# A change to a kernel

A Trainium2 kernel in raw Bass. Each change is traced through the code before it is run; then its result is given, and at the end why.

## The inputs

From the reference program:

~~~python
D_MODEL = 1024
BATCH = 1
SEQ = 512
DEPTH = 1
GRID_W = 64
CTX_LEN = 256
N_HEADS = 16
Q_RANK = 256
KV_RANK = 128
NOPE_DIM = 64
ROPE_DIM = 32
V_DIM = 64
ROPE_THETA = 10000.0
Q_BLOCK = 128
ATTN_SCALE = (NOPE_DIM + ROPE_DIM) ** -0.5
CONV_CH = D_MODEL
CONV_WIDTH = 31
CONV_HALF = CONV_WIDTH // 2
P_HEADS = 8
N_KEYS = 128
N_EXPERTS = N_KEYS * N_KEYS
P_DK = 256
P_TOPK = 16
P_CHUNK = 128
EPS = 1e-6
OFF_Q = 0
OFF_KV = Q_RANK
OFF_CONV = Q_RANK + KV_RANK + ROPE_DIM
OFF_GATE = OFF_CONV + 2 * CONV_CH
N_IN = OFF_GATE + 2 * D_MODEL
DEPTH_2 = 2
N_MIXERS = 2
N_A = (DEPTH_2 + 1) // 2
N_B = DEPTH_2 // 2
A_HEADS = 16
A_QK_DIM = 64
A_V_DIM = 64
A_KV_RANK = 256
IDX_HEADS = 8
IDX_DIM = 64
TOPK_MAX = 256
A_SPLITS = [A_HEADS * A_QK_DIM,
            A_HEADS * A_QK_DIM + A_KV_RANK,
            A_HEADS * A_QK_DIM + A_KV_RANK + IDX_HEADS * IDX_DIM,
            A_HEADS * A_QK_DIM + A_KV_RANK + IDX_HEADS * IDX_DIM + IDX_DIM]
A_IN = A_SPLITS[-1] + IDX_HEADS
def setup_inputs(seed=0):
    out = dict(first_inputs(seed))
    for name, value in second_inputs(seed + 1).items():
        if name != "x":
            out[name + "_2"] = value
    return out
def setup_inputs(seed=0):
    import zlib
    import numpy as np
    out = dict(_drawn_inputs(seed))
    spreads = {}
    factors = {'ctx': 3.555,
     'norm1_g': 5.769,
     'q_norm_g': 8.0,
     'kv_norm_g': 8.0,
     'conv_b': 6.969,
     'conv_ln_g': 5.741,
     'conv_ln_b': 8.0,
     'ada_b_2': 3.517,
     'a_kv_norm_2': 8.0,
     'b_subln_2': 8.0}
    for name, (base, spread) in spreads.items():
        noise = np.random.default_rng([zlib.crc32(name.encode()), seed]).standard_normal(out[name].shape)
        drawn = base * np.exp(spread * noise) if base else spread * noise
        out[name] = __import__('jax').numpy.asarray(drawn.astype(out[name].dtype))
    for name, factor in factors.items():
        out[name] = (out[name] * factor).astype(out[name].dtype)
    return out
~~~

## The kernel

This version passes the check below. Parts that the changes do not touch are left out, as marked.

~~~python
from contextlib import ExitStack
import numpy as np
import concourse.bass as bass
from concourse import mybir
F32 = mybir.dt.float32
F32R = mybir.dt.float32r
U32 = mybir.dt.uint32
ACT = mybir.ActivationFunctionType
ALU = mybir.AluOpType
AX = mybir.AxisListType
P = 128
D = 1024
KC = D // P
T = 512
# ... lines 15 to 18 left out
PAIRS = HEADS // 2
# ... lines 20 to 25 left out
NS = 128
ND = T - NS
NB = ND // P
GB = ND // 32
GI = GB // 2
# ... lines 31 to 40 left out
IW_SCALE = float(IDX_H) ** -0.5 * 64.0 ** -0.5
# ... lines 42 to 59 left out
R_F = R_G + GI + 1
# ... lines 61 to 69 left out
EARLY = 13 + GI
# ... lines 71 to 120 left out
def build(nc, w_all, w_mods, w_modr, c_rows, x_t, ctx_t, pack, trig, trig_q, sub_keys, rel_bias, bias_hot, b_lambda, w_uv, out):
    gates_dram = nc.dram_tensor("gates_scratch", [16, P, T], F32).ap()
    peer_gate_dram = nc.dram_tensor("peer_gate_scratch", [P, CHUNK_ROUNDS, GB, P], F32).ap()
    act_dram = nc.dram_tensor("act_scratch", [EARLY, P, RING, ND], F32).ap()
# ... lines 125 to 127 left out
    with ExitStack() as ctx:
        def sem(name):
            return ctx.enter_context(nc.semaphore(name))
        base = (nc.sbuf_base + 127) // 128 * 128
        def at(kb, name, shape, dt=F32):
            return nc.alloc_sbuf_tensor_at(name, shape, dt, offset=base + int(kb * 1024))
# ... lines 134 to 148 left out
        ident = at(122.5, "ident", [P, P])
# ... lines 150 to 160 left out
        iota = at(125, "iota", [P, P])
        S = 125.5
# ... lines 163 to 165 left out
        CQL = at(S + 27, "CQL", [P, 2, T], F32R)
        CKH = at(S + 31, "CKH", [P, KEYS], F32R)
        CKL = at(S + 34, "CKL", [P, KEYS], F32R)
        trig_sb = at(S + 37, "trig_sb", [P, T])
        CX = at(S + 39, "CX", [P, KC, TC])
        CH = at(S + 47, "CH", [P, KC, TC], F32R)
        CL = at(S + 55, "CL", [P, KC, TC], F32R)
        cqT = at(S + 63, "cqT", [P, 2, T])
        ckvT = at(S + 67, "ckvT", [P, KEYS])
        sig = [at(S + 70 + 2 * j, f"sig{j}", [P, T]) for j in range(2)]
        QT = [[at(kb + 2 * m, f"QT{x}_{m}", [P, T]) for m in range(2)] for x, kb in enumerate((S + 39, 107))]
        VT = at(S + 43, "VT", [P, KEYS])
        Vk = [at(kb, f"Vk{x}", [P, 6, P]) for x, kb in enumerate((S + 46, 104))]
        trig2 = at(S + 80, "trig2", [P, T])
        mrow = at(S + 47, "mrow", [P, T])
        cvec = at(118, "cvec", [P, 8, 32])
        rinvc = at(S + 79, "rinvc", [P, TC])
        Pm = [at(S + kb, f"Pm{j}", [P, KEYS]) for j, kb in enumerate((49, 52, 67))]
        PT = at(S + 55, "PT", [P, 6, T])
        turn_in = at(S + 37, "turn_in", [P, T])
        head_in = at(86, "head_in", [P, T])
        head_sc = at(102, "head_sc", [P, T])
        Mg = at(S + 17, "Mg", [P, KC, T])
        gate_sb = at(S + 33, "gate_sb", [P, KC, T])
        VH = at(S + 49, "VH", [P, KC, T], F32R)
        VL = at(S + 65, "VL", [P, KC, T], F32R)
        SK = at(S, "SK", [P, 16, P])
        qs = [at(S + 8 + 2 * j, f"qs{j}", [P, T]) for j in range(2)]
        left = at(S + 12, "left", [P, TB, NK])
        cand = at(S + 14, "cand", [P, TB, WIDE + LONG])
        cand2 = at(S + 18, "cand2", [P, TB, WIDE + LONG])
        hit = at(S + 22, "hit", [P, TB, 256])
        top_v = [at(S + 26 + m / 4, f"top_v{m}", [P, TB, TOPK]) for m in range(2)]
        top_i = [at(S + 26.5 + m / 4, f"top_i{m}", [P, TB, TOPK], U32) for m in range(2)]
        top_f = [at(S + 27 + m / 4, f"top_f{m}", [P, TB, TOPK]) for m in range(2)]
        best = at(S + 27.5, "best", [P, TB, TOPK])
        best_i = at(S + 27.75, "best_i", [P, TB, TOPK], U32)
        half_i = [at(S + kb, f"half_i{m}", [P, TB, TOPK], U32) for m, kb in enumerate((28, 28.25, 29.5, 29.75))]
        half_f = [at(S + 28.5 + m / 4, f"half_f{m}", [P, TB, TOPK]) for m in range(2)]
        zsum = at(S + 29, "zsum", [P, TB * PEER_H])
        zmax = at(S + 29.25, "zmax", [P, TB * PEER_H])
        E = [at(S + 76 + 2 * m, f"E{m}", [P, TB, PEER_H, TOPK]) for m in range(3)]
        crow = at(S + 76, "crow", [P, D])
        sc_sb = [at(S + 32 + 2 * g, f"sc_sb{g}", [P, TB, NK]) for g in range(16)]
        act_out = [at(104 + 2 * c, f"act_out{c}", [P, ND]) for c in range(RING)]
        Gs = [at(S + 16 * j, f"Gs{j}", [P, P, 32]) for j in range(2)]
# ... lines 212 to 217 stand in the diff
        WL = [at(S + 25.5 + 3 * j, f"WL{j}", [P, ND], F32R) for j in range(RING)]
        wf = [at(S + 36 + 1.5 * j, f"wf{j}", [P, ND]) for j in range(2)]
        up_act = [at(S + 39 + 1.5 * j, f"up_act{j}", [P, ND]) for j in range(2)]
        xrow = at(S + 42, "xrow", [P, D])
        Y = at(S + 46, "Y", [P, D])
        UV = [at(kb, f"UV{j}", [P, 2 * D]) for j, kb in enumerate((112, 48, S + 50, S + 58, S + 70, 104))]
        Z = [at(S + 4 * b, f"Z{b}", [P, D]) for b in range(NB)]
        crow2 = at(S + 78, "crow2", [P, D])
        crow3 = at(108, "crow3", [P, D])
        crow1 = at(S + 8, "crow1", [P, D])
        pair_i = at(S + 66, "pair_i", [P, NS], U32)
        pair_g = at(S + 66.5, "pair_g", [P, NS])
        pair_s = at(S + 67, "pair_s", [P, NS])
        pair_w = at(S + 67.5, "pair_w", [P, NS])
        pair_a = psum_row
        KVH = at(S, "KVH", [P, 2, T], F32R)
        KVL = at(S + 4, "KVL", [P, 2, T], F32R)
        M = [None] + [at(S + 8 + 2 * b, f"M{b + 1}", [P, T], F32R) for b in range(3)]
        ident_r = at(104, "ident_r", [P, P], F32R)
        kvT = at(S + 14, "kvT", [P, 2, T])
        iqT = at(S + 18, "iqT", [P, 4, T])
        ikT = at(S + 26, "ikT", [P, T])
        iwT = at(S + 28, "iwT", [P, T])
        IW = at(S + 30, "IW", [P, TB, IDX_H])
        top8 = at(S + 30.25, "top8", [P, 4, 8])
        score = [None] + [at(S + 31 + 2 * b, f"score{b + 1}", [P, T]) for b in range(3)]
        hotz = at(S + 38, "hotz", [BUCKETS + 1, BIAS_Z])
        relb = at(S + 40.5, "relb", [BUCKETS + 1, HEADS])
        lb_sb = at(S + 34, "lb_sb", [P, 256])
        brow = at(S + 41, "brow", [HEADS, BIAS_Z])
        Tb = [at(S + 14 + 2 * j, f"Tb{j}", [P, T]) for j in range(4)]
        Qa = at(S + 46, "Qa", [P, PAIRS, T])
        Ka = at(S + 62, "Ka", [P, PAIRS, T])
        Va = [at(kb, f"Va{p}", [P, TB, P]) for p, kb in
              enumerate((S + 22, S + 24, S + 28, 106, 112, 114, 116, 118))]
        q2 = [at(kb, f"q2_{j}", [P, T]) for j, kb in enumerate((S + 22, 106))]
        k2 = [at(kb, f"k2_{j}", [P, T]) for j, kb in enumerate((S + 24, 114))]
        vT2 = at(S + 26, "vT2", [P, T])
        v2 = [at(kb, f"v2_{j}", [P, TB, P]) for j, kb in enumerate((S + 28, 118))]
        ss = [at(S + 30 + 2 * j, f"ss{j}", [P, T]) for j in range(2)]
        P2 = [at(S + kb, f"P2_{j}", [P, T]) for j, kb in enumerate((78, 80, 34, 36))]
        E2 = P2 + ss
        PT2 = [at(kb, f"PT2_{j}", [P, TB, T]) for j, kb in enumerate((S + 38, 48))]
        OH = at(S + 46, "OH", [P, KC, T], F32R)
        OL = at(S + 62, "OL", [P, KC, T], F32R)
        HH = at(S, "HH", [P, 16, T], F32R)
        HL = at(S + 32, "HL", [P, 16, T], F32R)
        Y2 = at(S + 64, "Y2", [P, KC, T])
        ps = ctx.enter_context(nc.psum_tensor("ps", [P, 8, T], F32))
        psf = ps[:].rearrange("p b t -> p (b t)")
        def bank(b, n=T):
            return psf[:, b * T:b * T + n]
        def col(name, k=0, n=1):
            c = _cols[name] + k
            return pk[:, c:c + n]
        consts_in = sem("consts_in")
        x_in, ctx_in = sem("x_in"), sem("ctx_in")
        landed = [sem(f"landed{j}") for j in range(RING)]
        hi_done, lo_done, unit_done = sem("hi_done"), sem("lo_done"), sem("unit_done")
        mod_landed = [sem(f"mod_landed{j}") for j in range(2)]
        up_in = [sem(f"up_in{q}") for q in range(4)]
        mod_rows, mod_copied, mod_ready = sem("mod_rows"), sem("mod_copied"), sem("mod_ready")
        modx_used = sem("modx_used")
        trig_in, ckv_made = sem("trig_in"), sem("ckv_made")
        crow_in, crow_done = sem("crow_in"), sem("crow_done")
        consts_made, cvec_done, cvec_zero = sem("consts_made"), sem("cvec_done"), sem("cvec_zero")
        met = {n: sem(f"met_{n}") for n in ("pe", "act", "dve")}
        sq_done, sq_used, sums_done, root_done, rinv_done = (
            sem("sq_done"), sem("sq_used"), sem("sums_done"), sem("root_done"), sem("rinv_done"))
        norm_t, norm_f, norm_lo = sem("norm_t"), sem("norm_f"), sem("norm_lo")
        centred = sem("centred")
        x_made = sem("x_made")
        in_evac_a, in_evac_d = sem("in_evac_a"), sem("in_evac_d")
        sig_done, glu_done = sem("sig_done"), sem("glu_done")
        gate_free = sem("gate_free")
        gate_out = [sem(f"gate_out{j}") for j in range(2)]
        gen_mm, gen_out = sem("gen_mm"), sem("gen_out")
        s_done, max_done, exp_done, tp_done, tp_evac, pv_done, o_hi, o_lo = (
            sem("s_done"), sem("max_done"), sem("exp_done"), sem("tp_done"),
            sem("tp_evac"), sem("pv_done"), sem("o_hi"), sem("o_lo"))
        tap_done = sem("tap_done")
        rot_done = sem("rot_done")
        head_step = sem("head_step")
        wo_evac, pw_evac, out_evac, m_hi = sem("wo_evac"), sem("pw_evac"), sem("out_evac"), sem("m_hi")
        m_lo = sem("m_lo")
# ... lines 303 to 308 stand in the diff
        up_free = sem("up_free")
        act_saved = [sem(f"act_saved{x}") for x in range(2)]
        act_back = [sem(f"act_back{j}") for j in range(2)]
        w_done, wh_done, wl_done = sem("w_done"), sem("wh_done"), sem("wl_done")
        uv_in = [sem(f"uv_in{j}") for j in range(UV_RING)]
        rows_tp, rows_out = sem("rows_tp"), sem("rows_out")
        tok_done = sem("tok_done")
        dot_done, pair_ready, acc_done = sem("dot_done"), sem("pair_ready"), sem("acc_done")
        ix_evac, iw_tp, ix_mm, ix_relu, ix_add = (
            sem("ix_evac"), sem("iw_tp"), sem("ix_mm"), sem("ix_relu"), sem("ix_add"))
        ix_scored, ix_masked, masks_made = sem("ix_scored"), sem("ix_masked"), sem("masks_made")
        bias_mm, bias_out = sem("bias_mm"), sem("bias_out")
        lam_exp = sem("lam_exp")
        tables_in, relb_made = sem("tables_in"), sem("relb_made")
        out_done = sem("out_done")
        shared = ("q_ev", "k_ev", "v_ev", "vt", "vr", "s", "mx", "ex", "pd", "tp", "te", "pv", "oh", "ol")
        att = [{n: sem(f"{n}_{a}") for n in shared + own}
               for a, own in (("dsa", ("k_mm",)), ("diff", ("osq", "oss", "rt", "ort")))]
        bias_in = [sem(f"bias_in{j}") for j in range(4)]
        mlp = {n: sem(f"{n}_mlp") for n in ("free", "sq", "hh", "hl", "acc")}
        block = ctx.enter_context(nc.Block())
        class Tally(dict):
            def __missing__(self, k):
                return 0
        def meet(e, who, tally):
            tally["meet"] += 1
            e.drain().then_inc(met[who], 1)
            for n in met:
                if n != who:
                    e.wait_ge(met[n], tally["meet"])
        def split_hi(act, r, j):
            act.wait_ge(landed[j], 16 * r + 16)
            if not (isinstance(r, int) and r == 0):
                act.wait_ge(unit_done, RING * r + j + 1 - RING)
            nc.scalar.activation(w_hi[j][:], raw[j][:], ACT.Copy).then_inc(hi_done, 1)
        def split_lo(dve, r, j):
            dve.wait_ge(hi_done, RING * r + j + 1)
            nc.vector.tensor_tensor(w_lo[j][:], raw[j][:], w_hi[j][:].bitcast(F32),
                                    ALU.subtract).then_inc(lo_done, 1)
        def ahead(r, j):
            return (r, j + AHEAD) if j + AHEAD < RING else (r + 1, j + AHEAD - RING)
        def hi_ahead(act, r, j):
            split_hi(act, *ahead(r, j))
        def lo_ahead(dve, r, j):
            split_lo(dve, *ahead(r, j))
        def product(slot, weight_tiles, out_ap, rhs_pairs, start=True, stop=True):
# ... lines 355 to 421 left out
        def act_root(act, tl, n, w, e, b=4):
# ... lines 423 to 425 left out
            nc.scalar.activation(root[:, 0:w], bank(b, w), ACT.Sqrt, bias=eps[:, e:e + 1],
                                 scale=1.0 / (n * P)).then_inc(root_done, 1)
# ... lines 428 to 451 left out
        def act_affine(act, tl, n, w, func, a, b, hi=None, dst=None, k0=0):
            for k in range(k0, k0 + n):
                g = tl["f"]
                act.wait_ge(norm_t, tl["t"] + 1)
                if hi is not None:
                    if tl["lo"] >= 2:
                        act.wait_ge(norm_lo, tl["lo"] - 1)
                    nc.scalar.activation(hi(k), t_sb[g % 2][:, 0:w], func, bias=b(k), scale=a(k))
                    nc.scalar.activation(f_sb[g % 2][:, 0:w], t_sb[g % 2][:, 0:w], func, bias=b(k),
                                         scale=a(k)).then_inc(norm_f, 1)
                    tl["lo"] += 1
                else:
                    nc.scalar.activation(dst(k), t_sb[g % 2][:, 0:w], func, bias=b(k),
                                         scale=a(k)).then_inc(norm_f, 1)
# ... lines 466 to 497 left out
        def unfold4(b, src, used=None):
            for q in range(4):
                ins = nc.tensor.matmul(bank(b)[:, q * P:(q + 1) * P],
                                       ident[:, 32 * q:32 * q + 1].to_broadcast([P, P]), src,
# ... lines 502 to 505 left out
        def pe_turning(b, n):
            for _ in range(n):
                nc.tensor.matmul(bank(b, P), ones[:], ident[:], start=True, stop=True)
# ... lines 509 to 578 left out
        def _(sp):
# ... lines 580 to 601 left out
            sp.dma_start(crow[:], bass.AP(c_rows.tensor, 0, [[0, P], [1, D]])).then_inc(crow_in, 16)
            with sp.Fori(2, R_MLA + 1) as r:
# ... lines 604 to 626 left out
            with sp.Fori(R_PW + 5, R_DSA_IN + 1) as r:
# ... lines 628 to 644 left out
            with sp.Fori(R_DSA_IN + 4, R_MLP1 + 1) as r:
# ... lines 646 to 659 left out
            with sp.Fori(R_DIFF + 2, ROUNDS + 1) as r:
# ... lines 661 to 667 left out
        def _(pool):
# ... lines 669 to 671 left out
            g.memset(ident[:], 0.0)
# ... lines 673 to 675 left out
            g.iota(iota[:], pattern=[[1, P]], base=0, channel_multiplier=0,
                   allow_small_or_imprecise_dtypes=True)
            pool.drain()
            g.affine_select(out=ident[:], in_=ident[:], compare_op=ALU.not_equal, fill=1.0, base=0,
                            pattern=[[-1, P]], channel_multiplier=1).then_inc(consts_made, 1)
            with pool.Fori(0, GI) as i:
                for b in range(2):
                    pool.wait_ge(g_evac, 16 * i + 8 * b + 8)
                    pool.dma_start(peer_gate_dram[:, :, bass.ds(i * 2 + b, 1), :].rearrange("p r b x -> p r (b x)"),
                                   Gs[b][:].rearrange("p (r e) t -> p r (e t)", e=RING)).then_inc(g_out[b], 16)
            def gather(n):
                if n >= UV_RING:
                    pool.wait_ge(acc_done, n + 1 - UV_RING)
                g.indirect_dma_start(UV[n % UV_RING][:], None, w_uv,
                                     bass.IndirectOffsetOnAxis(ap=pair_i[:, n:n + 1], axis=0)).then_inc(
# ... lines 691 to 699 left out
            for b in range(2):
                pool.wait_ge(g_out[b], 16 * GI)
# ... lines 702 to 724 left out
            for a in range(2):
                if a:
                    pool.wait_ge(unit_done, RING * R_DIFF)
                for p in range(PAIRS):
                    for m in range(2):
                        if p >= 2:
                            pool.wait_ge(att[a]["mx"], 8 * (p - 1))
                        src = bass.AP(bias_row_dram, (2 * p + m) * P * BIAS_Z + P - 1,
# ... lines 733 to 751 left out
        def act_post(act, tl, layer, which, k0, final):
# ... lines 753 to 757 left out
            nc.scalar.activation(root[:, 0:P], rinv[:, 2 * P:3 * P], ACT.Sqrt, bias=eps[:, 1:2]).then_inc(root_done, 1)
# ... lines 759 to 774 left out
        def act_sources(act):
# ... lines 776 to 781 left out
            for p in range(PAIRS):
                hi_ahead(act, *unit_at(0, p, 0))
                act.wait_ge(unit_done, unit_count(0, p, 0))
                sc.activation(Qa[:, p, :], bank(4 + p % 2), ACT.Copy, scale=SCALE2).then_inc(A["q_ev"], 1)
# ... lines 786 to 795 left out
        def act_selected(act):
            sc, A = nc.scalar, att[0]
            def exponential(u, m):
                w, x, c = (u % TB + 1) * P, 2 * u + m, (2 * u + m) % 4
                act.wait_ge(A["mx"], x + 1)
                sc.activation(E2[x % 6][:, 0:w], E2[x % 6][:, 0:w], ACT.Exp, bias=nmax[:, c:c + 1], scale=-1.0,
# ... lines 802 to 826 left out
        def act_diff(act):
# ... lines 828 to 831 left out
            def query_out(p):
                act.wait_ge(unit_done, unit_count(1, p, 1))
                sc.activation(q2[p % 2][:], bank(3), ACT.Copy, scale=SCALE2).then_inc(A["q_ev"], 1)
# ... lines 835 to 844 left out
            def exponentials(u):
                w, c = (u % TB + 1) * P, 2 * u % 4
                for m in range(2):
                    e = E2[(2 * u + m) % 6][:, 0:w]
                    act.wait_ge(A["mx"], 2 * u + m + 1)
                    sc.activation(e, e, ACT.Exp, bias=nmax[:, c + m:c + m + 1], scale=-1.0,
# ... lines 851 to 862 left out
            def root_out(p):
                act.wait_ge(A["oss"], p + 1)
                sc.activation(root[:], bank(7), ACT.Sqrt, bias=eps[:, 1:2],
                              scale=1.0 / P).then_inc(A["rt"], 1)
            def head_out(p):
# ... lines 868 to 870 left out
                sc.activation(OH[:, p, :], t_sb[0][:], ACT.Copy, scale=lam[:, 5:6])
                sc.activation(f_sb[0][:], t_sb[0][:], ACT.Copy, scale=lam[:, 5:6]).then_inc(A["ort"], 1)
# ... lines 873 to 880 left out
            for p in range(PAIRS):
                u, more = TB * p, p + 1 < PAIRS
                exponentials(u + 1)
                if more:
# ... lines 885 to 892 left out
                if more:
# ... lines 894 to 898 left out
                if more:
                    query_out(p + 1)
                turned(u + 2)
                if more:
# ... lines 903 to 906 left out
                if more:
                    value_out(p + 1)
                turned(u + 3)
                if more:
# ... lines 911 to 914 left out
        def act_mlp(act, tl, a, r0):
            sc, L = nc.scalar, mlp
            for i in range(2):
                for n in range(16):
# ... lines 919 to 922 left out
                    sc.activation(t_sb[n % 2][:], bank(j), ACT.Relu).then_inc(L["free"], 1)
                    if (a, i, n) == (0, 0, 2):
                        act.dma_start(crow3[:], bass.AP(crow_dram, 0, [[0, P], [1, D]])).then_inc(crow_in, 16)
# ... lines 926 to 934 left out
        def _(act):
# ... lines 936 to 991 left out
            with act.Fori(1, 4) as i:
# ... lines 993 to 997 left out
            with act.Fori(0, 4) as i:
# ... lines 999 to 1007 left out
            def piece_out(p, k, b):
# ... lines 1009 to 1016 left out
                elif k == 2:
                    if p >= 2:
                        act.wait_ge(rot_done, p - 1)
                    ins = sc.activation(turn_in[:], bank(b), ACT.Copy, scale=SCALE1)
                elif k == 3:
                    sc.activation(QT[x][0][0:NOPE], psf[0:NOPE, b * T:b * T + T], ACT.Copy, scale=SCALE1)
                    ins = sc.activation(QT[x][1][0:NOPE], psf[NOPE:P, b * T:b * T + T], ACT.Copy, scale=SCALE1)
# ... lines 1024 to 1032 left out
            def exponential(t):
# ... lines 1034 to 1036 left out
                sc.activation(Pm[t % 3][:], bank(2 * (t % 2), KEYS), ACT.Exp, bias=nmax[:, t % 2:t % 2 + 1],
# ... lines 1038 to 1098 left out
            act.dma_start(crow1[:], bass.AP(c_rows.tensor, D, [[0, P], [1, D]])).then_inc(crow_in, 16)
# ... lines 1100 to 1114 left out
                act.wait_ge(out_evac, n + 1)
                act_squares(act, tl, lambda k: X[:, n, :], 1, T)
            act_root(act, tl, KC, T, 0)
            act_affine(act, tl, KC, T, ACT.Identity, lambda k: gain[:, k, 0:1],
                       lambda k: MODX[:, 8 + k:9 + k], hi=rhk)
            def scores_out(g):
                act.wait_ge(sc_done, g + 1)
                sc.activation(sc_sb[g][:].rearrange("p b k -> p (b k)"), bank(6 + g % 2),
                              ACT.Copy).then_inc(sc_evac, 1)
            def queries_out(i, r):
                for j in range(RING):
                    g = RING * i + j
                    hi_ahead(act, r, j)
                    act.wait_ge(unit_done, RING * r + j + 1)
                    if g >= 2:
                        act.wait_ge(sc_done, g - 1)
                    sc.activation(qs[g % 2][:], bank(4 + g % 2), ACT.Copy).then_inc(q_ready, 1)
                    if g:
                        scores_out(g - 1)
            def act_early(r, n, c, split=True):
                if split:
                    hi_ahead(act, r, c)
                act.wait_ge(unit_done, RING * r + c + 1)
                act.wait_ge(act_saved[c % 2], 32 * n + 16 * (c // 2))
                sc.activation(act_out[c][:], bank(c, ND), ACT.Gelu).then_inc(up_free, 1)
                act.wait_ge(up_free, RING * n + c + 1 + RING)
                act.dma_start(act_dram[n, :, c, :], act_out[c][:]).then_inc(act_saved[c % 2], 16)
            act.drain().then_inc(up_free, RING)
            act.wait_ge(crow_in, 48)
            queries_out(0, R_PQ)
            for i in range(1, 4):
                r = R_PQ + 3 * i - 2
                queries_out(i, r)
                for x in range(2):
                    for c in range(RING):
                        act_early(r + 1 + x, 2 * i - 2 + x, c)
            for x in range(5):
                for c in range(RING):
                    act_early(R_UP + x, 6 + x, c)
                    if x == 0 and c == 0:
                        scores_out(15)
            act.wait_ge(z_ready, 1)
            ev = E[2][:].rearrange("p a b c -> p (a b c)")
            sc.activation(ev, ev, ACT.Exp).then_inc(z_ready, 1)
            for c in range(2):
                act_early(R_UP + 5, 11, c)
            meet(act, "act", tl)
# ... lines 1162 to 1171 stand in the diff
                    act.wait_ge(g_mm, 16 * i + 8 * b + s + 9)
# ... lines 1173 to 1183 stand in the diff
            for c in range(RING):
                act_early(R_G + GI, EARLY - 1, c, c > 0)
            act.wait_ge(rows_tp, 1)
            for x in range(2):
                sc.activation(xrow[:, x * T:x * T + T], bank(4 + x), ACT.Copy).then_inc(rows_out, 1)
            def act_up(n):
                act.wait_ge(unit_done, RING * R_F + UP_AT[n] + 1)
                if n >= 2:
                    act.wait_ge(w_done, n - 1)
                sc.activation(up_act[n % 2][:], bank(n % 2, ND), ACT.Gelu).then_inc(up_free, 1)
            def act_w(n):
                act.wait_ge(w_done, n + 1)
                if n >= RING:
                    act.wait_ge(unit_done, RING * R_F + DOWN_AT[n - RING] + 1)
                sc.activation(WH[n % RING][:], wf[n % 2][:], ACT.Copy).then_inc(wh_done, 1)
            def pair_weight(n):
                act.wait_ge(dot_done, n + 1)
                sc.activation(pair_a[:, n % 4:n % 4 + 1], pair_s[:, n:n + 1], ACT.Gelu).then_inc(pair_ready, 1)
                act.wait_ge(pair_ready, 2 * n + 1)
                sc.activation(pair_w[:, n:n + 1], pair_a[:, n % 4:n % 4 + 1], ACT.Copy,
                              scale=pair_g[:, n:n + 1]).then_inc(pair_ready, 1)
            for i in range(STEPS):
                hi_ahead(act, R_F + i // RING, i % RING)
                if i in DOT_AT:
                    pair_weight(DOT_AT[i])
                if i and ORDER[i - 1][0] == "up":
                    act_up(ORDER[i - 1][1])
                for n in WEIGH_AT.get(i, ()):
                    act_w(n)
            act_root_table(act)
            for h in range(2):
                for b in range(NB):
                    if h * NB + b + 1 < 2 * NB:
                        act.wait_ge(tok_done, h * NB + b + 1)
                    else:
                        act.wait_ge(unit_done, RING * R_DSA_IN)
                    sc.activation(Z[b][:, h * T:h * T + T], bank(2 + h * NB + b), ACT.Copy).then_inc(rows_out, 1)
            for k in range(KC):
                act.wait_ge(x_made, k + 1)
                act_squares(act, tl, lambda x: X[:, k, :], 1, T)
            act_root(act, tl, KC, T, 0, 0)
            act_affine(act, tl, KC, T, ACT.Identity, lambda k: gain[:, k, 0:1],
                       lambda k: MOD2[:, k:k + 1], hi=rhk)
            act.dma_start(hotz[:], bias_hot).then_inc(tables_in, 16)
            act.dma_start(relb[0:BUCKETS, :], rel_bias).then_inc(tables_in, 16)
            for n in range(8):
                hi_ahead(act, R_DSA_IN + n // 4, n % 4)
                act.wait_ge(unit_done, RING * R_DSA_IN + n + 1)
                dst = kvT[:, n, :] if n < 2 else iqT[:, n - 2, :] if n < 6 else ikT[:] if n == 6 else None
                if dst is not None:
                    sc.activation(dst, bank(n), ACT.Copy).then_inc(ix_evac, 1)
                else:
                    sc.activation(iwT[0:IDX_H, :], psf[0:IDX_H, n * T:(n + 1) * T], ACT.Copy,
                                  scale=IW_SCALE).then_inc(ix_evac, 1)
# ... lines 1238 to 1244 left out
            for b in range(1, TB):
# ... lines 1246 to 1248 left out
                for h in range(IDX_H):
# ... lines 1250 to 1254 left out
                    sc.activation(sq[n % 2][:, 0:w], bank(n % 4, w), ACT.Relu).then_inc(ix_relu, 1)
# ... lines 1256 to 1261 left out
            act.dma_start(lb_sb[:], bass.AP(b_lambda.tensor, 0, [[0, P], [1, 256]])).then_inc(tables_in, 16)
# ... lines 1263 to 1268 left out
        def dve_mod(dve, slot, times, at_col, row=crow):
            dve.wait_ge(mod_landed[slot], 16 * times)
            nc.vector.scalar_tensor_tensor(mod_in[slot][:], mod_in[slot][:], 1.0, row[:], ALU.mult, ALU.mult,
                                           accum_out=at_col).then_inc(modx_used, 1)
        def dve_retrieve(dve, tl):
            v = nc.vector
            def pick(g, r, k0, k1, breaks):
# ... lines 1276 to 1336 left out
                for x in range(2):
                    if x:
                        dve.drain()
                    v.tensor_tensor(hit[:].rearrange("p b (x y) -> p (b x) y", y=TOPK),
                                    half_f[x][:].rearrange("p b x -> p (b x)").unsqueeze(2).to_broadcast(
                                        [P, TB * TOPK, TOPK]),
                                    iota[:, 0:TOPK].unsqueeze(1).to_broadcast([P, TB * TOPK, TOPK]), ALU.is_equal)
# ... lines 1344 to 1507 left out
        def dve_diff(dve):
# ... lines 1509 to 1546 left out
            for p in range(PAIRS):
                u, more = TB * p, p + 1 < PAIRS
# ... lines 1549 to 1551 left out
                if more:
# ... lines 1553 to 1558 left out
                if more:
# ... lines 1560 to 1567 left out
                if more:
# ... lines 1569 to 1571 left out
                if more:
# ... lines 1573 to 1633 left out
        def _(dve):
# ... lines 1635 to 1682 left out
            def taps(c, lo, hi):
                for t in range(lo, min(hi, CONV_W)):
                    w = pk[:, bass.ds(c * CONV_W + (_cols["conv_w"] + t), 1)]
                    y = ypad[:, c, t:t + T]
                    acc = f_sb[t % 2]
                    if t == 0:
                        dve.wait_ge(tap_done, 32 * c)
                        ins = v.tensor_scalar(acc[:], y, w, pk[:, bass.ds(c + _cols["conv_b"], 1)],
# ... lines 1691 to 1816 left out
                            dve_scale(dve, tl, yk, k, T)
                        dve_low(dve, tl, vhk, vlk, k - 1, T)
            dve.drain()
            v.tensor_tensor(MODX[:, 0:WO_MODS], MODX[:, 0:WO_MODS], col("b_mod", MOD_UP, WO_MODS), ALU.add)
            dve.drain()
            def merged_low(n):
                dve.wait_ge(m_hi, n + 1)
                v.tensor_tensor(RL[:, n, :], Mg[:, n, :], RH[:, n, :].bitcast(F32),
                                ALU.subtract).then_inc(m_lo, 1)
            def out_mod(u):
                for x in range(out_mods(u)):
                    m = tl["mod"]
                    if m == WO_MODS:
                        dve.wait_ge(crow_done, 2)
                    dve_mod(dve, m % 2, m // 2 + 1, MODX[:, m:m + 1], crow1)
                    tl["mod"] += 1
            tl["mod"] = WO_MODS
            for n in range(8):
                if n == 0:
                    dve.wait_ge(gate_in, 32)
                if n == 4:
                    dve.wait_ge(gate_in2, 16)
                lo_ahead(dve, R_PW + n // 4, n % 4)
                out_mod(n)
                dve.wait_ge(unit_done, RING * R_PW + n + 1)
                v.tensor_tensor(f_sb[0][:], bank(n % 4), gate_sb[:, n, :], ALU.mult)
                dve.drain()
                v.tensor_tensor(Mg[:, n, :], Mg[:, n, :], f_sb[0][:], ALU.add).then_inc(pw_evac, 1)
                if n:
                    merged_low(n - 1)
            merged_low(7)
            v.scalar_tensor_tensor(gain[:, :, 0], MODX[:, 16:24], 1.0, col("norm2_g", 0, 8), ALU.add, ALU.mult)
            for n in range(8):
                lo_ahead(dve, R_OUT + n // 4, n % 4)
                out_mod(8 + n)
                dve.wait_ge(unit_done, RING * R_OUT + n + 1)
                v.scalar_tensor_tensor(X[:, n, :], bank(n % 4), MODX[:, n:n + 1], X[:, n, :],
                                       ALU.mult, ALU.add).then_inc(out_evac, 1)
            dve_rinv(dve, tl, T)
            dve_scaled(dve, tl, xk, KC, T, rhk, rlk)
            dve_retrieve(dve, tl)
            meet(dve, "dve", tl)
            dve.wait_ge(e_tp, 4)
            for c in range(2, RING):
                lo_ahead(dve, R_UP + 5, c)
            iob = iota[:].unsqueeze(1).to_broadcast([P, 8, P])
# ... lines 1863 to 1869 stand in the diff
                    e2 = ET[1][:, bass.ds(i * 64 + 8 * s, 8)].unsqueeze(2).to_broadcast([P, 8, P])
                    v.tensor_tensor(B1[s % 4][:], e2, iob, ALU.is_equal).then_inc(hot_done, 1)
                    if s % 2:
                        lo_ahead(dve, i + R_G, s // 2)
            with dve.Fori(0, GI) as i:
                hots(i, 8)
            for c in range(RING):
                lo_ahead(dve, R_G + GI, c)
            def weigh(n):
                q, c = n // RING, n % RING
                if c == 0:
                    dve.wait_ge(gl_in[q % 2], 16 * (q // 2 + 1))
                    if q >= LATE:
                        dve.wait_ge(act_back[q % 2], 16 * ((q - LATE) // 2 + 1))
                if n < FUSED:
                    dve.wait_ge(up_free, RING * EARLY + RING + n + 1)
                if n >= 2:
                    dve.wait_ge(wl_done, n - 1)
                src = up_act[n % 2][:] if n < FUSED else act_in[q % 2][:, c, :]
                v.tensor_tensor(wf[n % 2][:].rearrange("p (b t) -> p b t", b=GB),
                                src.rearrange("p (b t) -> p b t", b=GB), GL[q % 2][:, :, 32 * c:32 * c + 32],
                                ALU.mult).then_inc(w_done, 1)
            def weigh_low(n):
                dve.wait_ge(wh_done, n + 1)
                v.tensor_tensor(WL[n % RING][:], wf[n % 2][:], WH[n % RING][:].bitcast(F32),
                                ALU.subtract).then_inc(wl_done, 1)
            def dot(n):
                u = UV[n % UV_RING]
                if n == 0:
                    dve.wait_ge(rows_out, 2)
                dve.wait_ge(uv_in[n % UV_RING], 16 * (n // UV_RING) + 16)
                v.scalar_tensor_tensor(u[:, 0:D], u[:, 0:D], 1.0, xrow[:], ALU.mult, ALU.mult,
                                       accum_out=pair_s[:, n:n + 1]).then_inc(dot_done, 1)
            def gathered(n):
                dve.wait_ge(pair_ready, 2 * n + 2)
                row, w = UV[n % UV_RING][:, D:2 * D], pair_w[:, n:n + 1]
                if n:
                    dve.wait_ge(acc_done, n)
                    ins = v.scalar_tensor_tensor(Y[:], row, w, Y[:], ALU.mult, ALU.add)
                else:
                    ins = v.tensor_scalar(Y[:], row, w, None, ALU.mult)
                ins.then_inc(acc_done, 1)
            for i in range(STEPS):
                if i in DOT_AT:
                    dot(DOT_AT[i])
                lo_ahead(dve, R_F + i // RING, i % RING)
# ... lines 1916 to 1979 left out
            v.tensor_copy(ident_r[:], ident[:])
# ... lines 1981 to 1989 left out
            with dve.Fori(0, SEL // 8 // RING - 1) as i:
# ... lines 1991 to 2020 left out
        def pe_sources(pe):
            A, main, kv = att[0], slab(RH, RL), slab(KVH, KVL, 0, 2)
            def flip(p):
# ... lines 2024 to 2028 left out
                for c in range(TB):
                    ins = nc.tensor.transpose(bank(2 + p % 2)[:, c * P:(c + 1) * P],
                                              vT2[:, c * P:(c + 1) * P], ident[:])
# ... lines 2032 to 2047 left out
        def pe_selected(pe):
# ... lines 2049 to 2070 left out
            def turn(u, m):
# ... lines 2072 to 2075 left out
                for c in range(b + 1):
                    ins = nc.tensor.transpose(bank(4 + m)[:, c * P:(c + 1) * P],
                                              E2[x % 6][:, c * P:(c + 1) * P], ident[:])
# ... lines 2079 to 2100 left out
        def pe_diff(pe, tl):
# ... lines 2102 to 2123 left out
            def flip(p):
                pe.wait_ge(A["v_ev"], p + 1)
                pe.wait_ge(A["k_ev"], p + 1)
                for c in range(TB):
                    ins = nc.tensor.transpose(bank(2)[:, c * P:(c + 1) * P],
                                              vT2[:, c * P:(c + 1) * P], ident[:])
# ... lines 2130 to 2142 left out
            def turn(u):
# ... lines 2144 to 2147 left out
                for c in range(b + 1):
                    ins = nc.tensor.transpose(bank(4 + u % 2)[:, c * P:(c + 1) * P],
                                              E2[2 * u % 6][:, c * P:(c + 1) * P], ident[:])
# ... lines 2151 to 2183 left out
            for p in range(PAIRS):
                u, more = TB * p, p + 1 < PAIRS
                scores(u + 1)
                if more:
# ... lines 2188 to 2194 left out
                if more:
# ... lines 2196 to 2202 left out
                if more:
# ... lines 2204 to 2207 left out
                if more:
# ... lines 2209 to 2212 left out
                if more:
# ... lines 2214 to 2265 left out
        def _(pe):
# ... lines 2267 to 2280 left out
            for j in range(4):
                ins = nc.tensor.transpose(bank(7)[:, j * P:(j + 1) * P], mrow[:, j * P:(j + 1) * P], ident[:])
# ... lines 2283 to 2306 left out
            with pe.Fori(1, 4) as i:
# ... lines 2308 to 2313 left out
            with pe.Fori(1, 4) as i:
# ... lines 2315 to 2321 left out
            def piece(p, k, b):
# ... lines 2323 to 2335 left out
                else:
                    if k == 6:
                        pe.wait_ge(gen_out, 8 * p + 6)
                    for c in range(4) if k == 6 else range(4, 6):
                        ins = nc.tensor.transpose(bank(b)[:, c % 4 * P:(c % 4 + 1) * P],
                                                  VT[:, c * P:(c + 1) * P], ident[:])
# ... lines 2342 to 2356 left out
            def turn(t, x):
# ... lines 2358 to 2360 left out
                for c in range(3):
                    ins = nc.tensor.transpose(bank(4 + x)[:, c * P:(c + 1) * P],
                                              Pm[t % 3][:, (3 * x + c) * P:(3 * x + c + 1) * P], ident[:])
# ... lines 2364 to 2377 left out
            def inverse_rows(p):
                pe.wait_ge(head_step, 4 * p + 2)
                for q in range(4):
                    for m in range(2):
                        c = 8 * (p % 2) + 4 * (q // 2) + 2 * m + q % 2
                        ins = mm(ps[VD * m:VD * m + VD, 6, q * P:(q + 1) * P],
                                 rrow[:, c:c + 1].to_broadcast([P, VD]), ident[:], start=True, stop=True)
# ... lines 2385 to 2468 left out
            dense = [(RH[:, k, 0:ND], RL[:, k, 0:ND]) for k in range(KC)]
            def up_one(r, n, c):
                pe.wait_ge(up_free, RING * n + c + 1)
                pe.wait_ge(lo_done, RING * r + c + 1)
                product(c, range(8), bank(c, ND), dense).then_inc(unit_done, 1)
            def up(r, n):
                for c in range(RING):
                    up_one(r, n, c)
            def up_fused(i, n):
                pe.wait_ge(up_free, RING * EARLY + n + 1 + (2 if n >= 2 else 0))
                pe.wait_ge(lo_done, RING * R_F + i + 1)
                product(i % RING, range(8), bank(n % 2, ND), dense).then_inc(unit_done, 1)
            def down(i, n):
                j, last = i % RING, n == CHUNKS - 1
                pe.wait_ge(wl_done, n + 1)
                pe.wait_ge(lo_done, RING * R_F + i + 1)
                if n == 0:
                    pe.wait_ge(rows_out, 2)
                    pe.wait_ge(up_free, RING * EARLY + RING)
                for h in range(2):
                    vh, vl = (x[j][:, 4 * h:4 * h + 4, :].rearrange("p a b -> p (a b)") for x in (w_hi, w_lo))
                    for b in range(NB):
                        o, tok = bank(2 + h * NB + b), slice(b * P, b * P + P)
                        mm(o, WH[n % RING][:, tok], vh, start=(n == 0), stop=False)
                        mm(o, WH[n % RING][:, tok], vl, start=False, stop=False)
                        ins = mm(o, WL[n % RING][:, tok], vh, start=False, stop=last)
                        if last and h * NB + b + 1 < 2 * NB:
                            ins.then_inc(tok_done, 1)
                ins.then_inc(unit_done, 1)
            queries(0, R_PQ)
            for i in range(1, 4):
                r = R_PQ + 3 * i - 2
                queries(i, r)
                up(r + 1, 2 * i - 2)
                up(r + 2, 2 * i - 1)
            up_one(R_UP, 6, 0)
            scores_of(15)
            for c in range(1, RING):
                up_one(R_UP, 6, c)
            for x in range(1, 5):
                up(R_UP + x, 6 + x)
            for c in range(2):
                up_one(R_UP + 5, 11, c)
            meet(pe, "pe", tl)
            for m in range(3):
                for b in range(NB):
                    ins = nc.tensor.transpose(bank(4 + m)[:, b * P:(b + 1) * P],
                                              E[m][:, b].rearrange("p h k -> p (h k)"), ident[:])
                ins.then_inc(e_tp, 1)
            for c in range(2, RING):
                up_one(R_UP + 5, 11, c)
            pe.drain().then_inc(g_mm, 8)
# ... lines 2521 to 2526 stand in the diff
                        ins = mm(bank(4 + s % 4)[:, x * P:(x + 1) * P], A1[s // 2 % 4][:, k, :],
                                 B1[s // 2 % 4][:, k, :], start=True, stop=True)
                    ins.then_inc(g_mm, 1)
                    if s % 4 == 3:
                        up_one(i + R_G, i + 12, s // 4)
            with pe.Fori(0, GI) as i:
                gates(i, 16)
            up(R_G + GI, EARLY - 1)
            pe.wait_ge(g_evac, 16 * GI)
            for k in range(KC):
                o = bank(4 + k // 4)[:, k % 4 * P:(k % 4 + 1) * P]
                mm(o, RH[:, k, ND:T].bitcast(F32), ident[:], start=True, stop=False)
                ins = mm(o, RL[:, k, ND:T].bitcast(F32), ident[:], start=False, stop=True)
            ins.then_inc(rows_tp, 1)
            for i, (kind, n) in enumerate(ORDER):
                if kind == "up":
                    up_fused(i, n)
                else:
                    down(i, n)
            pe.wait_ge(acc_done, NS)
            for k in range(KC):
                if k % 4 == 0:
                    pe.wait_ge(rows_out, 2 + NB * (k // 4) + NB)
                for b in range(TB):
                    ins = nc.tensor.transpose(bank(k)[:, b * P:(b + 1) * P],
                                              (Z[b] if b < NB else Y)[:, k * P:(k + 1) * P], ident[:])
                ins.then_inc(rows_tp, 1)
            tl["made"] += KC
            pe_sums(pe, tl, KC, T, 0)
            pe_turning(6, 28)
            pe_fresh(pe, tl, R_DSA_IN, (0, 1), main)
            for n in range(2, 8):
                if n == 4:
                    pe.wait_ge(root_done, tl["root"])
                pe_unit(pe, R_DSA_IN + n // 4, n % 4, n, main).then_inc(unit_done, 1)
            tl["lo"] += 2
            pe.wait_ge(ix_evac, 8)
            for b in range(TB):
                ins = nc.tensor.transpose(bank(5)[:, b * IDX_H:(b + 1) * IDX_H],
                                          iwT[0:IDX_H, b * P:(b + 1) * P], ident[0:IDX_H, 0:IDX_H])
            ins.then_inc(iw_tp, 1)
            pe_sums(pe, tl, 2, T)
            pe.wait_ge(tables_in, 48)
            pe.wait_ge(relb_made, 1)
            mm(ps[0:HEADS, 6, :], relb[:], hotz[:, 0:T], start=True, stop=True)
            mm(ps[0:HEADS, 7, 0:BIAS_Z - T], relb[:], hotz[:, T:BIAS_Z], start=True,
# ... lines 2573 to 2705 left out
~~~

## The check

Each version is built for the chip and then run in the instruction-level simulator with its race detector on. The run must end, and the outputs must be finite and agree with the reference within bounds. A version can fail by a data race, a semaphore race, a deadlock, NaN or inf, wrong values, a read of memory that it has not written, or a refusal by the build. The simulator fills memory that was never written with NaN and refuses most reads of bytes that still belong to an earlier tile.

## Change 1, to the kernel above

~~~diff
--- before.py
+++ after.py
@@ -212,6 +212,8 @@
         A1 = [at(S + 32 + 4 * j, f"A1_{j}", [P, 8, P]) for j in range(4)]
         B1 = [at(S + 48 + 4 * j, f"B1_{j}", [P, 8, P]) for j in range(4)]
         ET = [at(S + 70 + 2 * m, f"ET{m}", [P, T]) for m in range(3)]
+        ETn = at(S + 76, "ETn", [P, T])
+        apart = at(S + 68, "apart", [P, 4, P])
         GL = [at(S + 6 * j, f"GL{j}", [P, GB, P]) for j in range(2)]
         act_in = [at(S + 12 + 6 * j, f"act_in{j}", [P, RING, ND]) for j in range(2)]
         WH = [at(S + 24 + 3 * j, f"WH{j}", [P, ND], F32R) for j in range(RING)]
@@ -303,6 +305,7 @@
         gate_in, gate_in2 = sem("gate_in"), sem("gate_in2")
         q_ready, sc_done, sc_evac = sem("q_ready"), sem("sc_done"), sem("sc_evac")
         z_ready = sem("z_ready")
+        hot_act = sem("hot_act")
         e_tp, hot_done, g_mm, g_evac = sem("e_tp"), sem("hot_done"), sem("g_mm"), sem("g_evac")
         g_out = [sem(f"g_out{j}") for j in range(2)]
         gl_in = [sem(f"gl_in{j}") for j in range(2)]
@@ -1162,10 +1165,23 @@
             for m in range(3):
                 act.wait_ge(e_tp, m + 1)
                 sc.activation(ET[m][:, 0:ND], bank(4 + m, ND), ACT.Copy)
+            for m in range(3):
+                sc.activation(ET[m][:, ND:T], ident[:], ACT.Copy, scale=0.0)
+            act.drain()
+            sc.activation(ETn[:], ET[2][:], ACT.Copy, scale=-1.0)
             act.drain().then_inc(e_tp, 1)
             act.dma_start(crow2[:], bass.AP(crow_dram, 0, [[0, P], [1, D]])).then_inc(crow_in, 16)
             for c in range(2, RING):
                 act_early(R_UP + 5, 11, c)
+            def act_hots(i, s):
+                at_col = lambda m, y: m[:, bass.ds(i * 64 + (8 * s + 6 + y), 1)]
+                for y in range(2):
+                    sc.activation(apart[:, 2 * (s % 2) + y, :], iota[:], ACT.Abs, bias=at_col(ET[0], y), scale=-1.0)
+                act.drain()
+                for y in range(2):
+                    ins = sc.activation(A1[s % 4][:, 6 + y, :], apart[:, 2 * (s % 2) + y, :], ACT.Relu, bias=at_col(ET[2], y),
+                                        scale=at_col(ETn, y))
+                ins.then_inc(hot_act, 1)
             def act_gates(i, b):
                 act.wait_ge(g_out[b], 16 * i)
                 for s in range(8):
@@ -1173,11 +1189,15 @@
                     sc.activation(Gs[b][:, :, 4 * s:4 * s + 4],
                                   bank(4 + s % 4).rearrange("p (t e) -> p e t", t=4),
                                   ACT.Copy).then_inc(g_evac, 1)
+                    if s % 2:
+                        act_hots(i, 4 * b + s // 2 + 3)
                     if s % 4 == 3:
                         u = 2 * b + s // 4
                         hi_ahead(act, i + R_G + (u + 1) // RING, (u + 1) % RING)
                         act_early(i + R_G, i + 12, u, False)
             hi_ahead(act, R_G, 0)
+            for s in range(3):
+                act_hots(0, s)
             with act.Fori(0, GI) as i:
                 for b in range(2):
                     act_gates(i, b)
@@ -1863,7 +1883,7 @@
             def hots(i, n):
                 for s in range(n):
                     dve.wait_ge(g_mm, 16 * i + 2 * s + 2)
-                    for x in range(8):
+                    for x in range(6):
                         t = 8 * s + x
                         v.tensor_scalar(A1[s % 4][:, x, :], iota[:], ET[0][:, bass.ds(i * 64 + t, 1)],
                                         ET[2][:, bass.ds(i * 64 + t, 1)], ALU.is_equal, ALU.mult)
@@ -2521,6 +2541,7 @@
             def gates(i, n):
                 for s in range(n):
                     pe.wait_ge(hot_done, 8 * i + s // 2 + 1)
+                    pe.wait_ge(hot_act, 8 * i + s // 2 + 1)
                     pe.wait_ge(g_evac, 16 * i + max(s - 3, 0))
                     for x in range(4):
                         k = 4 * (s % 2) + x
~~~

### Trace

1. The hunks in order.
- SBUF: `ETn` at S+76..S+78 and `apart` at S+68..S+70, 2 KiB each.
- A new semaphore `hot_act`.
- ACT fills `ET[m][:, ND:T]`, makes `ETn`, and defines `act_hots`, which writes `apart` and `A1[s % 4][:, 6:8, :]`.
- `act_gates` calls `act_hots(i, 4 * b + s // 2 + 3)` after each odd s. Three calls stand before the loop.
- DVE `hots` builds x = 0..5 of A1, no longer 0..7. B1 is unchanged.
- PE `gates` adds a wait on `hot_act`.

2. Constants: ND = 384, NB = 3, GB = 12, GI = 6. ET covers S+70..S+76, E covers S+76..S+82, crow2 S+78..S+82, B1 S+48..S+64, and pair_w ends at S+68. Does `apart` hit a live buffer? VL (S+65..S+81) belongs to an earlier phase. UV[3] ends at S+66 and UV[4] starts at S+70. No printed buffer of the gate phase lies in S+68..S+70.

3. Does `ETn` destroy E[0]? PE transposes E[0] with the first `e_tp` increment, and ACT has waited for `e_tp` 3. Block 3 of E is not transposed here, so its users have to be earlier. The passing code overwrites E[1] and E[2] with crow2 right after this point, and the `meet` before it orders DVE's finished retrieval. The E[0] write follows that same meet, which orders any read of block 3 in the retrieval. Closed.

4. Initialisation and same-engine reads. ET columns 0..383 come from banks 4..6, columns 384..511 from ident times 0.0. Then `act.drain()`, the ETn write, and `act.drain().then_inc(e_tp, 1)`. DVE waits for 4, so it sees complete ET tiles. In `act_hots` the two Abs writes of `apart` are followed by `act.drain()` before Relu reads them. The slot `2 * (s % 2)` is rewritten two calls later, with a drain in between. Closed.

5. Arithmetic. Abs gives |e - iota|. Relu gives relu(g - g·d). At d = 0 it is g; at d = 1 it is exactly 0; beyond, it is negative and clipped, given g non-negative as an exponential over its sum. That matches `is_equal` times g. The activation-table page of the Trainium skill gives func(scale·in + bias) with per-partition pointers for both, so the operands are legal. It places abs and relu in every set as filler, so Gelu's set need not be left.

6. Which index does each call build? Before the loop: 0, 1, 2. With b = 0, s = 1, 3, 5, 7 gives 3, 4, 5, 6. With b = 1 it gives 7, 8, 9, 10. Indices 8, 9, 10 of trip i are 0, 1, 2 of trip i+1. The `hot_act` total is 3 + 48 = 51; PE's last need is 8·5 + 7 + 1 = 48. On trip 5 index 10 reads columns 320 + 86 and 320 + 87, that is 406 and 407, inside 512 and zero-filled. No bounds or NaN fault.

7. Can ACT overwrite an A1 slot that PE still reads? Index h = 4b + s//2 + 3 reuses the slot of h-4. PE finishes h-4 at `g_mm` = 8 + 16i + 2(h-4) + 2 = 16i + 8b + s + 9 for odd s. ACT waited for `16 * i + 8 * b + s + 9`. Exact. First trip, s = 1: index 3 is a fresh slot. DVE's wait 16i + 2s + 2 is the matching rule for its own six columns. The halves written by DVE and ACT are disjoint.

8. Deadlock? Three indices ahead let PE run s = 0..5. ACT needs `g_mm` 10, which is PE's s = 1, before it makes index 3, needed at PE's s = 6. PE's s = 6 also needs `g_evac` 3, given after ACT's s = 2, which lies past that call. In a middle trip ACT stays the same distance ahead. The `up_one` at PE's s = 3 needs `up_free`, issued earlier by ACT, and the split weights, issued earlier by ACT (hi) and DVE (lo). No cycle.

9. The three surplus calls on trip 5 (indices 8, 9, 10) write A1 slots 0, 1, 2, columns 6:8: S+35..36, S+39..40 and S+43..44. What uses those bytes next? WL[3] covers S+34.5..37.5 and is written by DVE only after `wh_done` from later ACT instructions. wf[0] and wf[1] end at S+39. up_act[0] and xrow are written by ACT itself later. Y begins at S+46. All writes are ordered, those of `up_act[0]` and `xrow` by ACT's own wait for `up_free` in the `act_early` after index 10.

10. The surplus calls also read ET[0], ET[2] and ETn. Who overwrites S+70..S+78? `UV` has its fifth buffer at S+70, `[P, 2 * D]` = 8 KiB, so S+70..S+78: ET[0], ET[1], ET[2] and ETn exactly. gather(4) waits for no `acc_done`, since 4 < UV_RING with six buffers. What orders the Pool queue? Its `Fori` ends on `g_evac` 16·5 + 8 + 8 = 96, and the gather function follows. In the old code that value sufficed: `g_evac` 96 implies `g_mm` 104, which implies `hot_done` 48, the last DVE read of ET.

11. Does `g_evac` 96 cover ACT's last read? In trip 5, b = 1, s = 7, ACT issues the Gs evacuation with `.then_inc(g_evac, 1)`, the 96th, and only then runs `act_hots(i, 4 * b + s // 2 + 3)` for index 10. Its two Abs read ET[0], its two Relu read ET[2] and ETn. Nothing printed on Pool waits for `hot_act`, and PE's waits stop at 48 where index 10 gives 51. `g_out` follows from `g_evac` 96 and does not cover it either. Index 9, issued at s = 5, sits before the 96th evacuation on ACT's strict FIFO and is covered. So one call's reads race with the gather that fills UV[4]. The read values no longer matter, as that A1 slot is not consumed, yet the accesses are unordered.

12. Could a later wait on Pool close it? `unit_done` of the final up round or a last `act_saved` would, because ACT issues those after index 10, the store that raises `act_saved` behind its own wait for `up_free`. UV[5] at 104 covers act_out and needs such a wait, yet it comes after UV[4] in the ring. Pool's lines between the gather function and the `g_out` waits are left out; whether one stands before gather(4) is not settled.

13. Weighing. The slot arithmetic, liveness, table set and values close. The one open edge is `act_hots` index 10 of trip 5, reading ET and ETn after the increment that used to release S+70. No printed line orders it, so the forecast is a data race between ACT's reads and the gather into UV[4], with doubt left for the unprinted Pool waits.

Verdict before the run: it fails with a data race (chance of passing: 44 in 100).

### Result

The version failed with a data race.

~~~text
RaceCondition: Single-core race (core 0)
WRITE(UV4_216) without proper synchronization with prior op READ(ET0_189) which is Activation instruction #1109, but this WRITE is only synchronized with Activation instructions through #1108. The current op is SDMA packets on SWDGE queue 0 (qPoolDynamic) engines 0,1,2,3,4,5,6,7,8,9,10,11,12,13,14,15 (#18 on engine 0).
Prior Instruction I-3789 : ACT Activation out=[dt.float32@apart_193_set:[[512, 128], [1, 128]]] in=[dt.float32@iota_92_set:[[128, 128], [1, 128]], dt.float32@ET0_189_set:R[Activation_tmp_3787][[512, 128], [1, 1]], -1, 0] func=ActivationFunctionType.Abs 
Current Instruction I-1027 :  PL DMACopy out=[dt.float32@UV4_216_set:[[2048, 128], [1, 2048]]] in=[dt.float32@w_uv_set:[[2048, 16384], [1, 2048]], dt.uint32@pair_i_224_set+4:[[128, 128], [1, 1]], R[Pool_last_index_1025]] queue=qPoolDynamic mode=Copy oob_is_err=True cce_op=AluOpType.bypass single_packet=False ant_dge_precooked=False  update:S[uv_in4]+=16
~~~

## Trying a fix

Step 11 found it. UV4_216 is the fifth gather buffer, pair_i+4 marks gather(4), and ET0_189 is read by Abs #1109 of index 10 on trip 5. The write is ordered only through Activation #1108, which fits the 96th Gs evacuation. Moving the call before that evacuation lets the existing `g_evac` release cover it.

~~~diff
--- before.py
+++ after.py
@@ -1187,9 +1187,9 @@
                 for s in range(8):
                     act.wait_ge(g_mm, 16 * i + 8 * b + s + 9)
+                    if s % 2:
+                        act_hots(i, 4 * b + s // 2 + 3)
                     sc.activation(Gs[b][:, :, 4 * s:4 * s + 4],
                                   bank(4 + s % 4).rearrange("p (t e) -> p e t", t=4),
                                   ACT.Copy).then_inc(g_evac, 1)
-                    if s % 2:
-                        act_hots(i, 4 * b + s // 2 + 3)
                     if s % 4 == 3:
                         u = 2 * b + s // 4
~~~

Index 10's Abs and Relu now precede the 96th `g_evac` increment on in-order ACT, so Pool's wait for 96 covers their reads of ET[0], ET[2] and ETn. The `g_mm` wait still precedes each call, so A1 slot reuse stays safe. `act_hots` waits for no semaphore, so delaying the evacuation adds no cycle. Counts and space are unchanged. The remaining risk is a later race or a numerical fault that the first one hid. Chance of passing: 87 in 100.

The patched version passed the check.

The patched version passed in the simulator and was not run on a chip. The move cures the fault: index 10's reads now precede the release that Pool takes. It gives up distance between matmul and evacuation, since at each odd s the bank is freed only after two Abs, a drain and two Relu. The surplus calls stay. A Pool wait for `hot_act` 51 before `gather(4)` would be another place to mend.

## Why change 1 failed

The rule comes from the message: a write must be ordered after the earlier reads of its bytes. Before the change no ACT instruction after the 96th evacuation read `ET`, so `pool.wait_ge(g_evac, 16 * i + 8 * b + 8)` was a full release.

By the code, index 10 lands in an A1 slot PE never consumes, and ACT rewrites those bytes as `xrow`. The output on a chip should therefore survive, though the access is truly unordered (not run).

The trace in hindsight. The forecast was right. Step 11 decided it; step 10 supplied the overlap with `UV[4]`. Step 7 is false at "PE finishes h-4 at `g_mm` = 8 + 16i + 2(h-4) + 2 = 16i + 8b + s + 9" and "Exact". For odd s, h-4 = 4b + s//2 - 1, which gives 16i + 8b + s + 7, so ACT's wait has 2 to spare. Step 9 is false at "WL[3] covers S+34.5..37.5": [P, ND] is 1.5 KiB, so it ends at S+36. Neither slip touches the cause, and the patched version keeps the `g_mm` wait ahead of each call. Step 12 left open, on left-out Pool lines, whether a wait stands before `gather(4)`; the message settles that none orders it. Step 12 is also false in its reason that ACT issues `unit_done`: PE's `product(...)` increments it. The last unit of the final up round comes after index 10 because PE waits there for `up_free` 76, which ACT completes only in the `act_early` that follows that call. Step 3 leaned on unprinted retrieval code.

To carry over. When a change makes an engine prepare work ahead inside a loop, check the surplus calls of the last trip: whether they read or write buffers after the increment that another queue takes as their release, even if their results are never used.
